# A change to a kernel

A Trainium2 kernel in raw Bass. Each change is traced through the code before it is run; then its result is given, and at the end why.

## The inputs

From the reference program:

~~~python
D_MODEL = 1024
BATCH = 1
SEQ = 256
DEPTH = 1
CHUNK = 64
POOL_GROUPS = 4
POOL_WINDOWS = (2, 4, 8, 16)
POOL_WIDTH = D_MODEL // 2
POOL_GROUP_DIM = POOL_WIDTH // POOL_GROUPS
SB_HEAD_DIM = 64
SB_HEADS = D_MODEL // 128
SB_WIDTH = SB_HEADS * SB_HEAD_DIM
SB_BLOCK = 128
MEM_LEN = 256
X_HEADS = 4
X_HEAD_DIM = D_MODEL // 16
X_WIDTH = X_HEADS * X_HEAD_DIM
N_BRANCHES = 3
D_FF = -(-8 * D_MODEL // (3 * 256)) * 256
RMS_EPS = 1e-6
IN_WIDTH = POOL_WIDTH + 3 * SB_WIDTH + X_WIDTH + N_BRANCHES * D_MODEL
HEAD_DIM = 64
MOBA_HEADS = 8
MOBA_BLOCK = 256
MOBA_TOPK = 3
DSA_HEADS = 8
DSA_MAX_TOPK = 256
IDX_HEADS = 8
IDX_DIM = 64
N_GROUPS = 4
EXPERTS_PER_GROUP = 8
N_EXPERTS = N_GROUPS * EXPERTS_PER_GROUP
EXPERT_TOPK = 2
EXPERT_FF = 512
DISPATCH_BLOCK = 256
Q_CHUNK = 128
ROPE_THETA = 10000.0
NEG = -1e30
MOBA_WIDTH = MOBA_HEADS * HEAD_DIM
DSA_WIDTH = DSA_HEADS * HEAD_DIM
IDX_SCALE = (IDX_HEADS * IDX_DIM) ** -0.5
IN_COLS = sum(IN_SIZES)
def setup_inputs(seed=0):
    out = dict(first_inputs(seed))
    for name, value in second_inputs(seed + 1).items():
        if name != "x":
            out[name + "_2"] = value
    return out
def setup_inputs(seed=0):
    import zlib
    import numpy as np
    out = dict(_drawn_inputs(seed))
    spreads = {}
    factors = {'pool_scale': 2.792,
     'norm_mem': 6.942,
     'norm_ffn_post': 3.063,
     'g_mix_2': 4.26,
     'g_ffn_2': 4.033,
     'b_group_2': 8.0,
     'b_expert_2': 16.01,
     'g_final_2': 8.093}
    for name, (base, spread) in spreads.items():
        noise = np.random.default_rng([zlib.crc32(name.encode()), seed]).standard_normal(out[name].shape)
        drawn = base * np.exp(spread * noise) if base else spread * noise
        out[name] = __import__('jax').numpy.asarray(drawn.astype(out[name].dtype))
    for name, factor in factors.items():
        out[name] = (out[name] * factor).astype(out[name].dtype)
    return out
~~~

## The kernel

This version passes the check below. Parts that the changes do not touch are left out, as marked.

~~~python
import numpy as np
import concourse.bass as bass
from concourse import mybir
F32 = mybir.dt.float32
F32R = mybir.dt.float32r
I32 = mybir.dt.int32
ACT = mybir.ActivationFunctionType
ALU = mybir.AluOpType
AX = mybir.AxisListType
P = 128
T = 256
TB = T // P
D = 1024
KC = D // P
DH = 64
HEADS = 8
X_HEADS = 4
FF = 2816
UNIT = 2048
UC = 256
# ... lines 21 to 26 stand in the diff
EFF = 512
SLOTS = 32
QUAD = 4
WINDOWS = (2, 4, 8, 16)
# ... lines 31 to 37 stand in the diff
TABLE_W = _at
def make_table():
    t = np.zeros((P, TABLE_W), np.float32)
    def put(name, value):
        a, b = TABLE[name]
        t[:, a:b] = value
    i, j = np.arange(P)[:, None], np.arange(P)[None, :]
    put("ident", i == j)
    put("later", i > j)
    put("before", i < j)
# ... lines 48 to 53 left out
    put("rotate", rot)
    put("keep", np.concatenate([i < j, np.ones((P, P)), i < j], 1))
    put("hide", np.where(np.concatenate([j <= i, np.ones((P, P), bool), j <= i], 1), 0.0, NEG))
# ... lines 57 to 59 left out
    put("sin", np.tile(np.sin(ang), (1, 2)))
    put("slot", np.arange(SLOTS)[None, :])
    put("rev", EXPERTS - np.arange(EXPERTS)[None, :])
    put("revg", GROUPS - np.arange(GROUPS)[None, :])
# ... lines 64 to 76 left out
def unit_plan(a):
    units = []
    def add(name, w, c0, kc=KC, cols=UC, k0=0, **more):
        src = w[k0 * P:(k0 + kc) * P, c0:c0 + cols].rearrange("(c p) n -> p c n", p=P)
# ... lines 81 to 97 left out
    def add_down(i):
        src = down[i * UC:(i + 1) * UC, :].rearrange("(c p) n -> p c n", p=P)
# ... lines 100 to 107 left out
    src = w2.rearrange("(c p) n -> p c n", p=P)
    units.append(dict(name="kiwi", kc=KC, cols=136, form="K",
                      src=[(0, DH, src[:, :, 3584:3584 + DH]), (DH, 136, src[:, :, 3584:3656])]))
# ... lines 111 to 125 left out
def step_plan(units):
# ... lines 127 to 181 left out
    assert not waiting
# ... lines 183 to 209 left out
def layers_kernel(nc, a, table, windows, out):
# ... lines 211 to 216 left out
    at = base
    def put(name, shape, dt):
        nonlocal at
        t = nc.alloc_sbuf_tensor_at(name, shape, dt, offset=at)
        at += -(-4 * int(np.prod(shape[1:])) // 32) * 32
        return t
    SLOT_B = 4 * UNIT
    arena_at = at
    arena = put("arena", [P, 12, UNIT], F32)
    ring = arena[:, 1:4, :]
    split_at = at
    w_hi = put("w_hi", [P, 3, UNIT], F32R)
    w_lo = put("w_lo", [P, 3, UNIT], F32R)
    split_end = at
    x_at = at
    x_hi = put("x_hi", [P, KC, T], F32R)
    x_lo = put("x_lo", [P, KC, T], F32R)
    o_at = at
    o_hi = put("o_hi", [P, 10, T], F32R)
    o_lo = put("o_lo", [P, 10, T], F32R)
# ... lines 237 to 242 stand in the diff
    stat = put("stat", [P, 8, 8], F32)
    sq_part = put("sq_part", [P, TB, 4], F32)
    minus_half = put("minus_half", [P, TB], F32)
    w_route = put("w_route", [P, KC, 36], F32)
    b_route = put("b_route", [P, 36], F32)
    softmax = put("softmax", [P, 16], F32)
    index_w = put("index_w", [P, TB, 8], F32)
    best8 = put("best8", [P, TB, 8], F32)
    passes_i = put("passes_i", [P, 1], I32)
    assert at <= nc.sbuf_usable_end, (at, nc.sbuf_usable_end)
    def const(name):
        lo, hi = TABLE[name]
        return tab[:, lo:hi]
    ident = const("ident")
# ... lines 257 to 259 left out
    def temp(name, shape, dt=F32, at_=None):
        nonlocal where
        if at_ is None:
            at_ = where
            where += 4 * int(np.prod(shape[1:]))
            assert where <= temp_end, name
        return nc.alloc_sbuf_tensor_at(name, shape, dt, offset=at_)
# ... lines 267 to 278 left out
    win = temp("win", [P, 4, CAUSAL], at_=arena_at)
    pool_w_sb = temp("pool_w_sb", [P, 4, P])
    mixed = temp("mixed", [P, 4, T], at_=gates_at + 16384 + 1024)
    x_f = temp("x_f", [P, KC, T], at_=gates_at)
    rstd_row = temp("rstd_row", [P, T], at_=arena_at + 6144)
    junk = temp("junk", [P, D], at_=temp_at)
    mem_tok = temp("mem_tok", [P, TB, D], at_=gates_at + 8192)
    rows = temp("rows", [36, P], at_=gates_at + 16384 + 5120)
    y_tok = temp("y_tok", [P, TB, D], at_=gates_at + 8192)
# ... lines 288 to 290 left out
    kb, qb = (temp(n, [P, 4, T]) for n in ("kb", "qb"))
    vb = temp("vb", [P, TB, 512])
    ki = temp("ki", [P, T])
    score = temp("score", [P, CAUSAL])
    work = temp("work", [P, CAUSAL])
    qi, ka, qa = (temp(n, [P, 4, T]) for n in ("qi", "ka", "qa"))
    va = temp("va", [P, TB, 512])
    assert where == arena_at + 10 * SLOT_B
    gates2 = temp("gates2", [P, 16, T])
# ... lines 300 to 305 stand in the diff
        nonlocal mo
        size = -(-4 * int(np.prod(shape[1:])) // 32) * 32
        if where is None:
            where = mo
            mo += size
        assert mo <= split_end, name
        return nc.alloc_sbuf_tensor_at(name, shape, dt, offset=where)
    assert o_end - o_at >= 16384 + 4096
    y_quad = moe("y_quad", [P, D], where=o_at + 16384)
# ... lines 315 to 323 stand in the diff
    gate_e = moe("gate_e", [P, TB, EXPERTS])
    rank = moe("rank", [P, TB, EXPERTS])
    slot_no = moe("slot_no", [P, SLOTS])
    one_hot = moe("one_hot", [P, TB, P])
    gated_hot = moe("gated_hot", [P, TB, P])
    gate_T = moe("gate_T", [P, T])
    xg = moe("xg", [P, KC, P])
    silu_e = moe("silu_e", [P, P])
    hid = moe("hid", [P, P])
    hid_T = moe("hid_T", [P, P])
    ps = nc.alloc_psum_tensor("ps", [P, 8, 512], F32)
# ... lines 335 to 339 left out
        bank = {"g": 0, "u": 1}.get(x["name"], turn % 2)
# ... lines 341 to 347 left out
    even_w, odd_w = ([slots(s, b) for s, b in zip(at3, (KC, KC, 4))] for at3 in SLOT_OF)
    third_w = [t[:, :, :].rearrange("p s (c n) -> p (s c) n", c=b // 2) for t, b in zip(third, (KC, KC, 4))]
    def sem(name):
        return nc.alloc_semaphore(name)
    landed = [sem(f"unit_landed{i}") for i in range(3)]
    hi_ready, lo_ready = sem("w_hi_ready"), sem("w_lo_ready")
    unit_done = sem("unit_done")
    out_act, out_dve = sem("unit_out_act"), sem("unit_out_dve")
    in_mem, in_rows, in_ident, in_table, in_win, in_mix = (
        sem(f"in_{n}") for n in ("mem", "rows", "ident", "table", "windows", "mix"))
    in_x = [sem("in_x0"), sem("in_x1")]
    in_gain = [sem("in_gain0"), sem("in_gain1")]
    h_ready, sq_ready, y_half, sq_half = sem("h_ready"), sem("sq_part_ready"), sem("ffn_y_half"), sem("ffn_sq_half")
    row_done, f_ready, xh_ready, x_ready = sem("rstd_row_done"), sem("x_f_ready"), sem("x_hi_ready"), sem("x_ready")
    half_ready, sig_ready = sem("minus_half_ready"), sem("gate_sigmoid")
    row_kept, gate2_scaled = sem("row_kept"), sem("gate2_scaled")
    gate_out, up_out = sem("ffn_gate_out"), sem("ffn_up_out")
    sum_ready, sum_hi, n3_ready = sem("merge_sum_ready"), sem("merge_hi"), sem("n3_ready")
    hg_ready, route_T, route_out = sem("hg_ready"), sem("route_T"), sem("route_out")
    vec_T = sem("vec_T")
    sq_done, mean_done, root_done, norm_T = (sem(n) for n in ("sq_done", "mean_done", "rstd_done", "norm_T"))
    pool_w, pool_mixed, pool_p, pool_out = (sem(n) for n in ("pool_w", "pool_mixed", "pool_p", "pool_out"))
    z_done, prep_done, exp_done, mid_ready, mid_done, expo_ready, a_done, right_ready, o_done, pair_out = (
        sem(n) for n in ("z_done", "prep_done", "exp_done", "mid_ready", "mid_done", "expo_ready", "a_done",
                         "right_ready", "o_done", "pair_out"))
    merged_ready = sem("merged_ready")
    act_hi, act_ready = sem("ffn_act_hi"), sem("ffn_act_ready")
# ... lines 375 to 381 stand in the diff
    in_third3 = [sem(f"third_w{n}_in") for n in (1, 3, 2)]
    route_in, route_exp = sem("route_in"), sem("route_exp")
    xg_part, hot_part, slot_moved = sem("xg_part"), sem("hot_part"), sem("slot_moved")
    hot_ready, xg_done, xg_ready, gt_done, gt_ready = (sem(n) for n in ("hot_ready", "xg_done", "xg_ready",
                                                                        "gt_done", "gt_ready"))
    e_w1 = sem("e_w1")
    e_up, e_silu, e_hid, e_T, e_hidT, e_y, e_yA, e_yD = (sem(n) for n in (
        "e_up", "e_silu", "e_hid", "e_T", "e_hidT", "e_y", "e_y_act", "e_y_dve"))
    comb_done, comb_added = sem("comb_done"), [sem("comb_added0"), sem("comb_added1")]
    fin_ready, fin_out = sem("final_ready"), sem("final_out")
    def landings(u):
        return 16 * sum(len(units[v]["src"]) for v in range(u % 3, u + 1, 3))
# ... lines 394 to 416 left out
    norm_event, post_event, moe_event, last_event = (0, 1, 3, 5), (2, 4), 6, 7
# ... lines 418 to 427 left out
    def _(sp):
        def load(u):
# ... lines 430 to 432 left out
            dst = ring[:, u % 3, 0:kc * cols].rearrange("p (c n) -> p c n", c=kc)
            for c0, c1, src in units[u]["src"]:
                sp.dma_start(dst[:, :, c0:c1], src).then_inc(landed[u % 3], 16)
        for tb in range(TB):
# ... lines 437 to 445 left out
        with sp.Fori(2, NF - 1) as i:
            addresses = [sp.snap(i * UC), sp.snap(i * UC + FF), sp.snap(i * 2 - 2)]
            freed = [sp.snap(i * 3 + (S2 - 3 + j - 2)) for j in range(3)]
            for j in range(3):
                s = (S2 + j) % 3
                sp.wait_ge(lo_ready, freed[j])
                if j < 2:
                    dst = ring[:, s, :].rearrange("p (c n) -> p c n", c=KC)
                    src = up_v[:, :, bass.ds(addresses[j], UC)]
                else:
                    dst = ring[:, s, :].rearrange("p (c n) -> p c n", c=2)
                    src = down_v[:, bass.ds(addresses[j], 2), :]
                sp.dma_start(dst, src).then_inc(landed[s], 16)
# ... lines 459 to 461 left out
        def expert_load(e, places, which, landing):
            src = sources[which][:, bass.ds(e, 1), :, :].rearrange("p e c n -> p (e c) n")
            sp.dma_start(places[which], src).then_inc(landing, 16)
# ... lines 465 to 500 left out
        for tb in range(TB):
            sp.wait_ge(fin_ready, tb + 1)
            sp.dma_start(out[0, P * tb:P * tb + P, :], n3[:, tb, :]).then_inc(fin_out, 16)
        sp.wait_ge(fin_out, 32)
    @block.gpsimd
    def _(pool):
# ... lines 507 to 520 left out
        def add_up(layer):
            g, n, u0 = ((gates, 8, first["merge"]), (gates2, 8, second_merge))[layer]
            for j in range(4):
                for b in (1, 2)[:2 - layer]:
                    u = u0 + (4 + 2 * j + b - 1 if layer == 0 else 4 + j)
                    total = g[:, 2 * j:2 * j + 2, :].rearrange("p a b -> p (a b)")
# ... lines 527 to 529 left out
                    nc.gpsimd.tensor_tensor(total, total, part, ALU.add).then_inc(sum_ready, 1)
# ... lines 531 to 533 left out
        for c0, n, w, b in ((0, GROUPS, "w_group_2", "b_group_2"), (GROUPS, EXPERTS, "w_expert_2", "b_expert_2")):
            pool.dma_start(w_route[:, :, c0:c0 + n], a[w][0].rearrange("(c p) n -> p c n", p=P))\
                .then_inc(in_route, 16)
            pool.dma_start(b_route[:, c0:c0 + n], a[b][0].partition_broadcast(P)).then_inc(in_route, 16)
# ... lines 538 to 555 left out
    def _(pe):
        mm = nc.tensor.matmul
# ... lines 558 to 579 left out
        def dense(x, bank, hi, lo, part_ready=None):
# ... lines 581 to 636 left out
        def row(n):
            pe.wait_ge(root_done, norm_event[n] + 1)
            for tb in range(TB):
                scale = stat[:, norm_event[n], 6 + tb:7 + tb].to_broadcast([P, P])
# ... lines 641 to 648 left out
        def norm(n):
# ... lines 650 to 658 left out
            if n == 0:
                pe.wait_ge(in_rows, 80)
                nc.tensor.transpose(ps[:, 7, 0:36], rows[:, :], ident[0:36, 0:36]).then_inc(vec_T, 1)
# ... lines 662 to 678 left out
        def middle(k, lo):
# ... lines 680 to 682 left out
            m, src = ps[:, (6, 2)[k % 2], :], prob_b[k % 2]
            if kind(k) == "sb":
                later = const("later")
# ... lines 686 to 712 left out
        def route_logits(r):
            pe.wait_ge(route_out, r + 1)
            if r == 0:
                pe.wait_ge(in_route, 64)
# ... lines 717 to 722 left out
        for step, *arg in plan:
# ... lines 724 to 744 left out
            elif step == "pool_window":
# ... lines 746 to 748 left out
                for g in range(4):
                    dst = ps[:, 6, T * g:T * g + T] if g < 2 else ps[:, 7, T * (g - 2):T * (g - 2) + T]
# ... lines 751 to 754 left out
            elif step == "pool_mix":
                pe.wait_ge(pool_mixed, 1)
                pe.wait_ge(in_mix, 16)
                for g in range(4):
                    dst = ps[:, 6, T * g:T * g + T] if g < 2 else ps[:, 7, T * (g - 2):T * (g - 2) + T]
# ... lines 760 to 785 left out
            elif step == "rope":
# ... lines 787 to 791 left out
                mm(ps[:, 7, 0:n], const("rotate"), prob_b[r % 2][:, 0:n], start=True, stop=True)\
                    .then_inc(rot_done, 1)
            elif step == "index":
                pe.wait_ge(rope_done, 3)
                for i in (arg[0], arg[0] + 1):
# ... lines 797 to 800 left out
                    mm(ps[:, bank, 0:P], q[:, 0:P], kk[:, 0:P], start=True, stop=True)
                    mm(ps[:, bank, P:CAUSAL], q[:, P:T], kk, start=True, stop=True).then_inc(ix_z, 1)
            elif step == "route":
# ... lines 804 to 807 left out
                for tb in range(TB):
                    for c in range(2):
                        last = nc.tensor.transpose(ps[:, 2 + r, T * c + P * tb:T * c + P * tb + P],
                                                   n3[:, tb, UC * r + P * c:UC * r + P * c + P], ident)
                last.then_inc(route_T, 1)
            elif step == "memory":
                if arg[0] == 0:
                    row(1)
            elif step in ("finish", "topk", "select", "sigmoid"):
                pass
# ... lines 818 to 830 stand in the diff
            if not looped:
                pe.wait_ge(n3_ready, 2)
# ... lines 833 to 839 stand in the diff
            for tb in range(TB):
                last = nc.tensor.transpose(ps[:, 0, P * tb:P * tb + P], gated_hot[:, tb, :], ident)
            last.then_inc(gt_done, 1)
            pe.wait_ge(xg_part, q + 1)
            pe.wait_ge(xg_ready, q + 1)
            for e in range(QUAD):
                if looped:
                    places, landing = (even_w, odd_w)[e % 2], landed_w[e % 2]
# ... lines 848 to 852 left out
                done = pe.snap(e0 + e) if looped else e
                for n in range(2):
                    pe.wait_ge(landing[n], arrived)
                    for c in range(KC):
                        for g in range(4):
                            last = mm(ps[SLOTS * g:SLOTS * g + SLOTS, 4 + e % 2, P * n:P * n + P],
                                      xg[:, c, SLOTS * e:SLOTS * e + SLOTS], places[n][:, c, P * g:P * g + P],
                                      start=c == 0, stop=c == KC - 1, tile_position=(0, SLOTS * g))
                    last.then_inc((e_w1, e_up)[n], 1)
                pe.wait_ge(e_hid, done + 1)
                nc.tensor.transpose(ps[:, 6, 0:P], hid[:, :], ident).then_inc(e_T, 1)
# ... lines 864 to 885 left out
    def _(act):
        chain = [0]
        fn = nc.scalar.activation
        def link(ins):
            chain[0] += 1
            ins.then_inc(act_chain, 1)
            act.wait_ge(act_chain, chain[0])
        nc.scalar.add_instruction(mybir.InstLoadActFuncSet(act_func_set_id=EXP_AND_LN, ins=[], outs=[],
                                                           name=nc.get_next_instruction_name()))
        act.dma_start(ident, table[:, 0:P]).then_inc(in_ident, 16)
# ... lines 896 to 906 left out
        def split_one(u):
# ... lines 908 to 912 left out
            fn(w_hi[:, u % 3, 0:n], ring[:, u % 3, 0:n], ACT.Copy).then_inc(hi_ready, 1)
        def split_ffn(i, j):
# ... lines 915 to 920 left out
            fn(w_hi[:, s, :], ring[:, s, :], ACT.Copy).then_inc(hi_ready, 1)
        copies = {"mk": mk, "q": q1, "k": k1, "xq": xq}
        tokens = {"mv": mv, "p": p_tok, "v": v1, "vb": vb, "va": va}
        def evacuate(u):
# ... lines 925 to 928 left out
            if name in copies:
                scale = 0.125 if name in ("q", "xq") else 1.0
                dst = copies[name][:, 2 * j:2 * j + 2, :].rearrange("p a b -> p (a b)")
                fn(dst, full, ACT.Copy, scale=scale).then_inc(out_act, 1)
            elif name in tokens:
                dst = tokens[name]
# ... lines 935 to 937 left out
                else:
                    for tb in range(TB):
                        ins = fn(dst[:, tb, UC * j:UC * j + UC], full[:, UC * tb:UC * tb + UC], ACT.Copy,
                                 scale=stat[:, norm_event[3], 6 + tb:7 + tb])
                        link(ins) if tb == 0 else ins.then_inc(out_act, 1)
            elif name in ("gate", "gate2"):
                dst = (gates if name == "gate" else gates2)[:, 2 * j:2 * j + 2, :]
                fn(dst.rearrange("p a b -> p (a b)"), full, ACT.Copy).then_inc(out_act, 1)
            elif name == "kiwi":
                act.wait_ge(sq_done, 4)
                link(fn(score_b[0][0:8, 0:T], full[0:8, T:2 * T], ACT.Copy, scale=512.0 ** -0.5))
                fn(prob_b[0][:, 0:T], full[:, 0:T], ACT.Copy).then_inc(out_act, 1)
            elif name in ROPED:
# ... lines 951 to 953 left out
                fn(prob_b[r % 2][:, :], full, ACT.Copy).then_inc(out_act, 1)
            else:
                raise ValueError(name)
        def squares(event, src, ready, junk=junk):
# ... lines 958 to 961 left out
        def norm_hi(n, g):
            act.wait_ge(f_ready, 4 * n + g + 1)
            fn((x_hi, o_hi)[n][:, 2 * g:2 * g + 2, :].rearrange("p a b -> p (a b)"),
               x_f[:, 2 * g:2 * g + 2, :].rearrange("p a b -> p (a b)"), ACT.Copy).then_inc(xh_ready, 1)
        def column_squares(src, j, count, junk=junk):
# ... lines 967 to 970 left out
        def scores(k):
            s = k % 2
            if kind(k) == "sb":
# ... lines 974 to 978 left out
                fn(score_b[s][:, 0:CAUSAL], score_b[s][:, 0:CAUSAL], ACT.Ln, bias=1.0).then_inc(exp_done, 1)
            else:
                act.wait_ge(prep_done, k - 7)
                scale = 1.0 if kind(k) == "x" else 0.125
                c = (0, T, 2 * T) if kind(k) == "x" else (0, P, CAUSAL)
                src = ps[:, 4 + s, :] if kind(k) == "x" else score_b[s]
# ... lines 985 to 989 left out
        def middle(k):
            if k >= 12:
                act.wait_ge(mid_done, k + 1)
                fn(right_b[k % 2][:, 0:CAUSAL], ps[:, (6, 2)[k % 2], 0:CAUSAL], ACT.Copy).then_inc(right_ready, 1)
            if kind(k) == "sb":
                act.wait_ge(expo_ready, k + 1)
                fn(right_b[k % 2][:, 0:CAUSAL], expo_b[k % 2][:, 0:CAUSAL], ACT.Exp).then_inc(a_done, 1)
        used = 0
        for step, *arg in plan:
# ... lines 999 to 1010 left out
            elif step == "residual":
# ... lines 1012 to 1023 left out
                for g in range(4):
                    act.wait_ge(norm_T, 4 * n + g + 1)
                    for c in (2 * g, 2 * g + 1):
                        ins = fn(x_hi[:, c, :], ps[:, 2 + g, T * (c % 2):T * (c % 2) + T], ACT.Copy,
                                 scale=vec[:, gain_at[n] + c:gain_at[n] + c + 1])
# ... lines 1029 to 1051 left out
            elif step == "sigmoid":
# ... lines 1053 to 1056 left out
                for b, j in arg[1]:
                    part = g[:, 8 * b + 2 * j:8 * b + 2 * j + 2, :].rearrange("p a b -> p (a b)")
                    fn(part, part, ACT.Sigmoid).then_inc(sig_ready, 1)
            elif step == "finish":
# ... lines 1061 to 1063 left out
                fn(x_hi[:, 2 * j:2 * j + 2, :].rearrange("p a b -> p (a b)"),
                   g[:, 2 * j:2 * j + 2, :].rearrange("p a b -> p (a b)"), ACT.Copy).then_inc(sum_hi, 1)
# ... lines 1066 to 1077 left out
            elif step == "index":
                for i in (arg[0], arg[0] + 1):
# ... lines 1080 to 1082 left out
                    fn(score_b[i % 2][:, 0:CAUSAL], ps[:, 4 + i % 2, 0:CAUSAL], ACT.Relu).then_inc(ix_relu, 1)
            elif step == "ffn":
                def gate(i):
                    act.wait_ge(gate_out, i + 1)
                    fn(silu_g[:, :], silu_g[:, :], ACT.Silu).then_inc(out_act, 1)
                def triple(i):
                    for j in range(3):
                        split_ffn(i, j)
                        if j == 0:
                            gate(i)
                for j in range(2):
                    split(G0 + j + 2)
                    if j == 0:
                        gate(0)
                ffn_loop(act, triple)
# ... lines 1098 to 1106 stand in the diff
        def quad_body(q):
            e0 = act.snap(q * QUAD) if not isinstance(q, int) else 0
            act.wait_ge(xg_done, q + 1)
            fn(xg[:, 0:4, :].rearrange("p a b -> p (a b)"), ps[:, 2, :], ACT.Copy).then_inc(xg_part, 1)
            act.wait_ge(gt_done, q + 1)
            fn(gate_T[:, :], ps[:, 0, 0:T], ACT.Copy).then_inc(gt_ready, 1)
            for e in range(QUAD):
                act.wait_ge(e_up, e0 + (e + 1))
                fn(silu_e[:, :], ps[:, 4 + e % 2, 0:P], ACT.Silu).then_inc(e_silu, 1)
                act.wait_ge(e_y, e0 + (e + 1))
                for g in (0, 1):
                    fn(y_quad[SLOTS * e:SLOTS * e + SLOTS, UC * g:UC * g + UC],
                       ps[SLOTS * g:SLOTS * g + SLOTS, 7, 0:UC], ACT.Copy).then_inc(e_yA, 1)
# ... lines 1120 to 1122 left out
        with act.Fori(1, n_pass * (EXPERTS // QUAD)) as q:
            quad_body(q)
        act.wait_ge(comb_done, n_pass * (EXPERTS // QUAD * TB))
        squares(last_event, h, lambda tb: act.wait_ge(comb_added[tb], n_pass * (EXPERTS // QUAD)), y_quad)
    @block.vector
    def _(dve):
        chain = [0]
        v = nc.vector
        def link(ins):
            chain[0] += 1
            ins.then_inc(dve_chain, 1)
            dve.wait_ge(dve_chain, chain[0])
# ... lines 1135 to 1139 left out
        def split_one(u):
            n = units[u]["kc"] * units[u]["cols"]
            dve.wait_ge(hi_ready, u + 1)
            v.tensor_tensor(w_lo[:, u % 3, 0:n], ring[:, u % 3, 0:n], w_hi[:, u % 3, 0:n].bitcast(F32),
                            ALU.subtract).then_inc(lo_ready, 1)
# ... lines 1145 to 1176 left out
        def norm_lo(n, g):
# ... lines 1178 to 1180 left out
            v.tensor_tensor(flat(lo[:, part, :]), flat(x_f[:, part, :]), flat(hi[:, part, :]).bitcast(F32),
                            ALU.subtract).then_inc(x_ready, 1)
# ... lines 1183 to 1185 left out
        def post(n):
# ... lines 1187 to 1189 left out
            else:
                dve.wait_ge(unit_done, G0 + 3 * NF)
                dve.wait_ge(in_gain[1], 16)
                for i, tb in enumerate((1, 0)):
                    if i:
                        dve.wait_ge(sq_half, 2)
                    for half in range(2):
                        v.tensor_tensor(y_tok[:, tb, 512 * half:512 * half + 512], ps[:, 4 + 2 * tb + half, :],
                                        gain_rows[1][:, 512 * half:512 * half + 512], ALU.mult).then_inc(y_half, 1)
# ... lines 1199 to 1209 left out
            for g in range(6):
                if g < 4:
                    cols = slice(UC * g, UC * g + UC)
                    for tb in range(TB):
                        v.scalar_tensor_tensor(h[:, tb, cols], y_tok[:, tb, cols],
                                               stat[:, post_event[n], 6 + tb:7 + tb], h[:, tb, cols], ALU.mult,
                                               ALU.add).then_inc(h_ready, 1)
# ... lines 1217 to 1221 left out
        def maxima(k):
            kd, z, s = kind(k), ps[:, 4 + k % 2, :], k % 2
            dve.wait_ge(z_done, k + 1)
            if kd != "sb":
# ... lines 1226 to 1228 left out
                else:
                    hide = const("hide") if kd == "moba" else score[:, :]
# ... lines 1231 to 1235 left out
                v.tensor_scalar(softmax[:, 8 * s:8 * s + 2], softmax[:, 8 * s + 4:8 * s + 6],
                                -1.0 if kd == "x" else -0.125, None, ALU.mult).then_inc(prep_done, 1)
        def take_middle(k):
            m = ps[:, (6, 2)[k % 2], :]
            dve.wait_ge(mid_done, k + 1)
            if kind(k) == "sb":
                v.tensor_tensor(expo_b[k % 2][:, 0:CAUSAL], expo_b[k % 2][:, 0:CAUSAL], m[:, 0:CAUSAL],
                                ALU.subtract).then_inc(expo_ready, 1)
# ... lines 1244 to 1246 left out
        def take_pair(k):
            if k % 2:
# ... lines 1249 to 1251 left out
                v.tensor_tensor(o_lo[:, c, :], o, o_hi[:, c, :].bitcast(F32), ALU.subtract).then_inc(pair_out, 1)
        def weights(k):
            kd, z, s = kind(k), ps[:, 4 + k % 2, :], k % 2
            dve.wait_ge(exp_done, k + 1)
            if kd == "sb":
# ... lines 1257 to 1259 left out
                v.tensor_tensor(soft, soft, const("keep"), ALU.mult).then_inc(mid_ready, 1)
# ... lines 1261 to 1267 left out
        def keep_past(k):
            if kind(k) == "sb":
                dve.wait_ge(a_done, k + 1)
                right = right_b[k % 2][:, 0:CAUSAL]
                v.tensor_tensor(right, right, const("keep"), ALU.mult).then_inc(right_ready, 1)
        def merge(u):
# ... lines 1274 to 1278 left out
            v.tensor_tensor(part, part, ps[:, bank_of[u], :], ALU.mult).then_inc(out_dve, 1)
        def finish(j, layer):
            count = 4 * layer + j + 1
            dve.wait_ge(sum_hi, count)
            v.tensor_tensor(flat(x_lo[:, 2 * j:2 * j + 2, :]), flat((gates, gates2)[layer][:, 2 * j:2 * j + 2, :]),
                            flat(x_hi[:, 2 * j:2 * j + 2, :]).bitcast(F32), ALU.subtract).then_inc(merged_ready, 1)
        roped = {"qi": qi, "kb": kb, "qb": qb, "ka": ka, "qa": qa}
        def rope(r, u):
# ... lines 1287 to 1289 left out
            dst = ki[:, :] if r == 0 else flat(roped[name][:, 2 * units[u]["j"]:2 * units[u]["j"] + 2, :])
            link(v.tensor_tensor(expo_b[s][:, 0:n], prob_b[s][:, 0:n], const("cos")[:, 0:n], ALU.mult))
            dve.wait_ge(rot_done, r + 1)
            link(v.tensor_tensor(right_b[s][:, 0:n], ps[:, 7, 0:n], const("sin")[:, 0:n], ALU.mult))
            v.tensor_tensor(dst, expo_b[s][:, 0:n], right_b[s][:, 0:n], ALU.add).then_inc(rope_done, 1)
        def ffn():
            def gate(i, done):
# ... lines 1297 to 1299 left out
                v.tensor_tensor(halves(silu_g[:, :]), halves(ps[:, 0, :]), row_twice, ALU.mult).then_inc(gate_out, 1)
            def up(i, done):
                dve.wait_ge(unit_done, done)
                v.tensor_tensor(halves(act_f[:, :]), halves(ps[:, 1, :]), row_twice, ALU.mult).then_inc(out_dve, 1)
                dve.wait_ge(out_dve, i + (outs(G0 - 1, True) + 1))
                dve.wait_ge(out_act, i + (outs(G0 - 1, False) + 1))
                v.tensor_tensor(act_f[:, :], act_f[:, :], silu_g[:, :], ALU.mult).then_inc(up_out, 1)
                dve.wait_ge(up_out, i + 1)
            def parts(i):
# ... lines 1309 to 1311 left out
                v.tensor_tensor(lo, act_f[:, :], hi.bitcast(F32), ALU.subtract).then_inc(act_ready, 1)
# ... lines 1313 to 1331 left out
        v.memset(ones[:, :], 1.0).then_inc(dve_chain, 1)
        chain[0] += 1
        used = 0
        for step, *arg in plan:
# ... lines 1336 to 1375 left out
            elif step == "unit":
# ... lines 1377 to 1395 left out
                elif units[u]["name"] == "out2":
# ... lines 1397 to 1405 left out
                    v.tensor_tensor(n3[:, :, UC * j:UC * j + UC], part, gain, ALU.mult).then_inc(hg_ready, 1)
            elif step == "pool_mix":
                dve.wait_ge(pool_p, 1)
                for g in range(4):
                    src = ps[:, 6 + g // 2, T * (g % 2):T * (g % 2) + T]
# ... lines 1411 to 1431 left out
            elif step == "route":
                r = arg[0]
                dve.wait_ge(route_T, r + 1)
# ... lines 1435 to 1437 left out
            elif step == "index":
                for i in (arg[0], arg[0] + 1):
                    dve.wait_ge(ix_relu, i + 1)
                    for tb, (c0, c1) in enumerate(columns):
                        w, src = index_w[:, tb, i:i + 1], score_b[i % 2][:, c0:c1]
                        if i == 0:
                            ins = v.tensor_scalar(score[:, c0:c1], src, w, None, ALU.mult)
                        else:
                            ins = v.scalar_tensor_tensor(score[:, c0:c1], src, w, score[:, c0:c1], ALU.mult, ALU.add)
                        link(ins) if tb == 0 else ins.then_inc(ix_acc, 1)
                    dve.wait_ge(ix_acc, i + 1)
                if arg[0] == 6:
                    link(v.tensor_tensor(work[:, :], score[:, :], const("hide"), ALU.add))
            elif step == "topk":
                for tb, (c0, c1) in enumerate(columns):
                    link(v.max(best8[:, tb, :], work[:, c0:c1]))
                    link(v.match_replace(work[:, c0:c1], best8[:, tb, :], work[:, c0:c1], TAKEN))
            elif step == "select":
# ... lines 1456 to 1461 stand in the diff
        dve.wait_ge(in_route, 64)
        for tb in range(TB):
            link(v.scalar_tensor_tensor(logits[:, tb, :], ps[:, 6 + tb, 0:36], stat[:, moe_event, 6 + tb:7 + tb],
# ... lines 1465 to 1517 stand in the diff
            v.tensor_copy(passes_i[:, :], r_s[:, 8, 1:2]).then_inc(passes_ready, 1)
            dve.wait_ge(passes_ready, 1)
        def quad_body(q, i, again=None):
            looped = not isinstance(q, int)
            e0 = dve.snap(q * QUAD) if looped else 0
            at_e = dve.snap(i * QUAD) if looped else i * QUAD
            slots = slot_no[:, :].unsqueeze(1).to_broadcast([P, QUAD, SLOTS])
            if again is not None:
                dve.wait_ge(slot_moved, again)
            for tb in range(TB):
                mine = rank[:, tb, bass.ds(at_e, QUAD)].unsqueeze(2).to_broadcast([P, QUAD, SLOTS])
# ... lines 1529 to 1534 stand in the diff
                ins = v.tensor_tensor(gated_hot[:, tb, :].rearrange("p (e s) -> p e s", e=QUAD), hot, gate, ALU.mult)
            ins.then_inc(hot_ready, 1)
            if not looped:
                count_passes()
            dve.wait_ge(xg_done, q + 1)
            v.tensor_copy(flat(xg[:, 4:8, :]), ps[:, 3, :]).then_inc(xg_ready, 1)
            for e in range(QUAD):
                done = dve.snap(e0 + (e + 1)) if looped else e + 1
                dve.wait_ge(e_silu, done)
                v.tensor_tensor(hid[:, :], silu_e[:, :], ps[:, 4 + e % 2, P:2 * P], ALU.mult).then_inc(e_hid, 1)
# ... lines 1545 to 1550 left out
            for tb in range(TB):
                dve.wait_ge(comb_done, q * 2 + (tb + 1))
                for half in range(2):
                    part = h[:, tb, 512 * half:512 * half + 512]
                    ins = v.tensor_tensor(part, part, ps[:, 2 * tb + half, :], ALU.add)
# ... lines 1556 to 1558 left out
        with dve.Fori(1, EXPERTS // QUAD) as i:
            quad_body(i, i)
        n_pass = dve.value_load(passes_i[0:1, 0:1], min_val=1, max_val=T // SLOTS)
        with dve.If(n_pass > 1):
            with dve.Fori(1, n_pass) as again:
                v.tensor_scalar(slot_no[:, :], slot_no[:, :], float(SLOTS), None, ALU.add).then_inc(slot_moved, 1)
# ... lines 1565 to 1568 left out
        for tb in range(TB):
# ... lines 1570 to 1573 left out
        for tb in range(TB):
# ... lines 1575 to 1597 left out
~~~

## The check

Each version is built for the chip and then run in the instruction-level simulator with its race detector on. The run must end, and the outputs must be finite and agree with the reference within bounds. A version can fail by a data race, a semaphore race, a deadlock, NaN or inf, wrong values, a read of memory that it has not written, or a refusal by the build. The simulator fills memory that was never written with NaN and refuses most reads of bytes that still belong to an earlier tile.

## Change 1, to the kernel above

~~~diff
--- before.py
+++ after.py
@@ -21,6 +21,7 @@
 EPS = 1e-6
 NEG = -1e30
 TAKEN = -3e38
+PAD = -2.5e38
 TOPK = T // 4
 GROUPS, PER_GROUP = 4, 8
 EXPERTS = GROUPS * PER_GROUP
@@ -31,7 +32,7 @@
 CAUSAL = P + T
 TABLE = {}
 _at = 0
-for _name, _n in (("ident", P), ("later", P), ("before", P), ("rotate", P), ("keep", CAUSAL), ("hide", CAUSAL),
+for _name, _n in (("ident", P), ("before", P), ("later", P), ("rotate", P), ("keep", CAUSAL), ("hide", CAUSAL),
                   ("cos", 2 * T), ("sin", 2 * T), ("slot", SLOTS), ("rev", EXPERTS), ("revg", GROUPS), ("steps", 8)):
     TABLE[_name] = (_at, _at + _n)
     _at += _n
@@ -237,6 +238,7 @@
     o_end = at
     h = put("h", [P, TB, D], F32)
     gain_rows = [put(f"gain_row{i}", [P, D], F32) for i in range(2)]
+    tab_at = at
     tab = put("tab", [P, TABLE_W], F32)
     vec = put("vec", [P, 36], F32)
     ones = put("ones", [P, P], F32)
@@ -300,6 +302,8 @@
     third = [nc.alloc_sbuf_tensor_at(f"third_w{n}", [P, 2, UNIT], F32, offset=o)
              for n, o in ((1, x_at), (3, split_at), (2, split_at + 2 * SLOT_B))]
     n3 = nc.alloc_sbuf_tensor_at("n3", [P, TB, D], F32, offset=o_at)
+    assert TABLE["sin"][1] - TABLE["later"][0] == TB * D
+    n3g = nc.alloc_sbuf_tensor_at("n3g", [P, TB, KC, P], F32, offset=tab_at + 4 * TABLE["later"][0])
     n3T = nc.alloc_sbuf_tensor_at("n3T", [P, KC, T], F32, offset=o_at + 8192)
     mo = split_at + 4 * SLOT_B
     def moe(name, shape, dt=F32, where=None):
@@ -315,9 +319,9 @@
     logits = moe("logits", [P, TB, 36])
     exp_in = moe("exp_in", [P, TB, 36])
     exp_out = moe("exp_out", [P, TB, 36])
-    masked_e = moe("masked_e", [P, TB, EXPERTS])
-    pick = moe("pick", [P, TB, EXPERTS])
-    pick_one = moe("pick_one", [P, TB, EXPERTS])
+    masked_e = moe("masked_e", [P, TB, EXPERTS + 6])
+    left_e = moe("left_e", [P, TB, EXPERTS + 6])
+    top2 = moe("top2", [P, TB, 8])
     pick_g = moe("pick_g", [P, TB, GROUPS])
     r_s = moe("r_s", [P, 16, TB])
     chosen = moe("chosen", [P, TB, EXPERTS])
@@ -375,7 +379,7 @@
     rot_done, rope_done, wi_T = sem("rot_done"), sem("rope_done"), sem("wi_out")
     ix_z, ix_relu, ix_acc = sem("index_z"), sem("index_relu"), sem("index_acc")
     act_chain, dve_chain = sem("act_chain"), sem("dve_chain")
-    in_route = sem("in_route")
+    in_route, count_done = sem("in_route"), sem("count_done")
     logit_done, route_sel, rank_done, passes_ready = (sem(n) for n in ("logit_done", "route_sel", "rank_done",
                                                                        "passes_ready"))
     landed_w = [[sem(f"{parity}_w{n}") for n in (1, 3, 2)] for parity in ("even", "odd")]
@@ -818,13 +822,14 @@
             else:
                 raise ValueError(step)
         route_logits(3)
+        for _ in range(16):
+            mm(ps[:, 2, 0:P], ones[:, :], ident, start=True, stop=True)
         pe.wait_ge(route_sel, 1)
-        before = const("before")
-        mm(ps[:, 1, 0:EXPERTS], before, chosen[:, 0, :], start=True, stop=True)
-        mm(ps[:, 1, EXPERTS:2 * EXPERTS], before, chosen[:, 1, :], start=True, stop=False)
-        mm(ps[:, 1, EXPERTS:2 * EXPERTS], ones[:, :], chosen[:, 0, :], start=False, stop=True)
+        mm(ps[:, 1, 0:2 * EXPERTS], const("before"), chosen[:, :, :].rearrange("p b e -> p (b e)"), start=True,
+           stop=False)
+        mm(ps[:, 1, EXPERTS:2 * EXPERTS], ones[:, :], chosen[:, 0, :], start=False, stop=True).then_inc(rank_done, 1)
         mm(ps[:, 1, 64:64 + EXPERTS], ones[:, :], chosen[:, 0, :], start=True, stop=False)
-        mm(ps[:, 1, 64:64 + EXPERTS], ones[:, :], chosen[:, 1, :], start=False, stop=True).then_inc(rank_done, 1)
+        mm(ps[:, 1, 64:64 + EXPERTS], ones[:, :], chosen[:, 1, :], start=False, stop=True).then_inc(count_done, 1)
         def quad_body(q):
             looped = not isinstance(q, int)
             e0 = pe.snap(q * QUAD) if looped else 0
@@ -833,7 +838,7 @@
             pe.wait_ge(hot_part, q * 2 + 2)
             for c in range(KC):
                 for tb in range(TB):
-                    last = mm(ps[:, 2 + c // 4, P * (c % 4):P * (c % 4) + P], n3[:, tb, c:D:KC],
+                    last = mm(ps[:, 2 + c // 4, P * (c % 4):P * (c % 4) + P], n3g[:, tb, c, :],
                               one_hot[:, tb, :], start=tb == 0, stop=tb == 1)
             last.then_inc(xg_done, 1)
             pe.wait_ge(hot_ready, q + 1)
@@ -1098,9 +1103,9 @@
                 split(S2 + 3 * (NF - 1) + 2)
                 used = G0 + 3 * NF
         act.wait_ge(root_done, moe_event + 1)
-        act.wait_ge(route_T, 4)
         for tb in range(TB):
-            fn(n3[:, tb, :], n3[:, tb, :], ACT.Copy, scale=stat[:, moe_event, 6 + tb:7 + tb]).then_inc(n3_ready, 1)
+            fn(n3g[:, tb, :, :], n3[:, tb, :].rearrange("t (p c) -> t c p", c=KC), ACT.Copy,
+               scale=stat[:, moe_event, 6 + tb:7 + tb]).then_inc(n3_ready, 1)
         act.wait_ge(route_in, 1)
         fn(exp_out[:, :, :].rearrange("p a b -> p (a b)"), exp_in[:, :, :].rearrange("p a b -> p (a b)"), ACT.Exp)\
             .then_inc(route_exp, 1)
@@ -1456,6 +1461,9 @@
                 link(v.tensor_scalar(score[:, :], work[:, :], TAKEN / 2, NEG, ALU.is_gt, ALU.mult))
                 link(v.tensor_tensor(score[:, :], score[:, :], const("hide"), ALU.add))
         dve.wait_ge(hg_ready, 4)
+        v.memset(masked_e[:, :, EXPERTS:], PAD)
+        v.memset(top2[:, :, :], PAD)
+        link(v.tensor_scalar(slot_no[:, :], const("slot"), 1.0, None, ALU.add))
         dve.wait_ge(sq_ready, 8)
         gather_squares(moe_event, 4)
         dve.wait_ge(logit_done, 1)
@@ -1465,53 +1473,48 @@
                                         b_route[:, :], ALU.mult, ALU.add))
         def wide(x, n):
             return x.unsqueeze(2).to_broadcast([P, TB, n])
-        def per_token(x, n):
-            return x.unsqueeze(1).to_broadcast([P, TB, n])
         def tt(dst, a_, b_, op):
             link(v.tensor_tensor(dst, a_, b_, op))
-        def biggest(dst, src, n):
-            link(v.tensor_reduce(dst, src, AX.X, ALU.max))
-        def first_of(dst, src, top, rev, n, place):
-            tt(dst, src, wide(top, n), ALU.is_equal)
-            tt(dst, dst, per_token(rev, n), ALU.mult)
-            biggest(place, dst, n)
-            tt(dst, dst, wide(place, n), ALU.is_equal)
-        gmax, place, gsum, best, second, total, share = (r_s[:, i, :] for i in range(7))
+        gmax, place, gsum, _, _, total, share = (r_s[:, i, :] for i in range(7))
         lg, le = logits[:, :, 0:GROUPS], logits[:, :, GROUPS:36]
-        biggest(gmax, lg, GROUPS)
+        link(v.tensor_reduce(gmax, lg, AX.X, ALU.max))
+        tt(pick_g[:, :, :], lg, wide(gmax, GROUPS), ALU.is_equal)
+        tt(pick_g[:, :, :], pick_g[:, :, :], const("revg").unsqueeze(1).to_broadcast([P, TB, GROUPS]), ALU.mult)
+        link(v.tensor_reduce(place, pick_g[:, :, :], AX.X, ALU.max))
+        tt(pick_g[:, :, :], pick_g[:, :, :], wide(place, GROUPS), ALU.is_equal)
+        link(v.tensor_scalar(pick_g[:, :, :], pick_g[:, :, :], 1.0, -NEG, ALU.subtract, ALU.mult))
+        own = pick_g[:, :, :].unsqueeze(3).to_broadcast([P, TB, GROUPS, PER_GROUP])
+        real = masked_e[:, :, 0:EXPERTS]
+        tt(real.rearrange("p b (g e) -> p b g e", g=GROUPS), le.rearrange("p b (g e) -> p b g e", g=GROUPS), own,
+           ALU.add)
+        for tb in range(TB):
+            link(v.max(best8[:, tb, :], masked_e[:, tb, 0:EXPERTS]))
+        link(v.tensor_copy(top2[:, :, 0:2], best8[:, :, 0:2]))
+        for tb in range(TB):
+            link(v.match_replace(left_e[:, tb, :], top2[:, tb, :], masked_e[:, tb, :], TAKEN))
+        v.tensor_scalar(chosen[:, :, :], left_e[:, :, 0:EXPERTS], TAKEN / 2 + PAD / 2, None, ALU.is_lt)\
+            .then_inc(route_sel, 1)
+        dve.wait_ge(route_sel, 1)
         tt(exp_in[:, :, 0:GROUPS], lg, wide(gmax, GROUPS), ALU.subtract)
-        first_of(pick_g[:, :, :], lg, gmax, const("revg"), GROUPS, place)
-        own = pick_g[:, :, :].unsqueeze(3).to_broadcast([P, TB, GROUPS, PER_GROUP])
-        dst, hidden = (t[:, :, :].rearrange("p b (g e) -> p b g e", g=GROUPS) for t in (masked_e, pick))
-        tt(dst, le.rearrange("p b (g e) -> p b g e", g=GROUPS), own, ALU.mult)
-        link(v.tensor_scalar(hidden, own, 1.0, -NEG, ALU.subtract, ALU.mult))
-        tt(dst, dst, hidden, ALU.add)
-        biggest(best, masked_e[:, :, :], EXPERTS)
-        v.tensor_tensor(exp_in[:, :, GROUPS:36], masked_e[:, :, :], wide(best, EXPERTS), ALU.subtract)\
+        v.tensor_tensor(exp_in[:, :, GROUPS:36], real, wide(best8[:, :, 0], EXPERTS), ALU.subtract)\
             .then_inc(route_in, 1)
-        first_of(chosen[:, :, :], masked_e[:, :, :], best, const("rev"), EXPERTS, place)
-        link(v.scalar_tensor_tensor(masked_e[:, :, :], chosen[:, :, :], 2 * NEG, masked_e[:, :, :], ALU.mult,
-                                    ALU.add))
-        biggest(second, masked_e[:, :, :], EXPERTS)
-        first_of(pick_one[:, :, :], masked_e[:, :, :], second, const("rev"), EXPERTS, place)
-        v.tensor_tensor(chosen[:, :, :], chosen[:, :, :], pick_one[:, :, :], ALU.add).then_inc(route_sel, 1)
-        dve.wait_ge(route_sel, 1)
-        link(v.tensor_scalar(slot_no[:, :], const("slot"), 1.0, None, ALU.add))
-        dve.wait_ge(route_exp, 1)
-        link(v.tensor_reduce(gsum, exp_out[:, :, 0:GROUPS], AX.X, ALU.add))
-        link(v.reciprocal(gsum, gsum))
-        link(v.tensor_reduce(total, exp_out[:, :, GROUPS:36], AX.X, ALU.add))
-        link(v.reciprocal(total, total))
-        tt(gate_e[:, :, :], exp_out[:, :, GROUPS:36], wide(total, EXPERTS), ALU.mult)
-        tt(gate_e[:, :, :], gate_e[:, :, :], chosen[:, :, :], ALU.mult)
-        link(v.tensor_reduce(share, gate_e[:, :, :], AX.X, ALU.add))
-        link(v.reciprocal(share, share))
-        tt(share, share, gsum, ALU.mult)
-        tt(gate_e[:, :, :], gate_e[:, :, :], wide(share, EXPERTS), ALU.mult)
         dve.wait_ge(rank_done, 1)
         link(v.scalar_tensor_tensor(flat(rank[:, :, :]), ps[:, 1, 0:2 * EXPERTS], 1.0, flat(chosen[:, :, :]), ALU.add,
                                     ALU.mult))
+        def gate_weights():
+            dve.wait_ge(route_exp, 1)
+            link(v.tensor_reduce(gsum, exp_out[:, :, 0:GROUPS], AX.X, ALU.add))
+            link(v.reciprocal(gsum, gsum))
+            link(v.tensor_reduce(total, exp_out[:, :, GROUPS:36], AX.X, ALU.add))
+            link(v.reciprocal(total, total))
+            tt(gate_e[:, :, :], exp_out[:, :, GROUPS:36], wide(total, EXPERTS), ALU.mult)
+            tt(gate_e[:, :, :], gate_e[:, :, :], chosen[:, :, :], ALU.mult)
+            link(v.tensor_reduce(share, gate_e[:, :, :], AX.X, ALU.add))
+            link(v.reciprocal(share, share))
+            tt(share, share, gsum, ALU.mult)
+            tt(gate_e[:, :, :], gate_e[:, :, :], wide(share, EXPERTS), ALU.mult)
         def count_passes():
+            dve.wait_ge(count_done, 1)
             link(v.tensor_reduce(r_s[:, 8, 0:1], ps[:, 1, 64:64 + EXPERTS], AX.X, ALU.max))
             link(v.tensor_scalar(exp_in[:, 0, 0:8], const("steps"), r_s[:, 8, 0:1], None, ALU.is_lt))
             link(v.tensor_reduce(r_s[:, 8, 1:2], exp_in[:, 0, 0:8], AX.X, ALU.add))
@@ -1529,6 +1532,8 @@
                 hot = one_hot[:, tb, :].rearrange("p (e s) -> p e s", e=QUAD)
                 v.tensor_tensor(hot, slots, mine, ALU.is_equal).then_inc(hot_part, 1)
                 dve.wait_ge(hot_part, q * 2 + (tb + 1))
+            if not looped:
+                gate_weights()
             for tb in range(TB):
                 hot = one_hot[:, tb, :].rearrange("p (e s) -> p e s", e=QUAD)
                 gate = gate_e[:, tb, bass.ds(at_e, QUAD)].unsqueeze(2).to_broadcast([P, QUAD, SLOTS])
~~~

### Trace

1. The diff, hunk by hunk.
- `PAD = -2.5e38` is added.
- The table order becomes ident, before, later, rotate, keep, hide, cos, sin.
- `tab_at` is recorded, and `n3g` [P,2,8,128] F32 is placed over `tab` from `later` to the end of `sin`.
- `masked_e` becomes [P,2,38]. `left_e` [P,2,38] and `top2` [P,2,8] replace `pick` and `pick_one`.
- Semaphore `count_done` is added.
- PE gets 16 extra matmuls into bank 2. The rank matmuls are merged and `rank_done` moves two matmuls earlier. The last matmul increments `count_done`. The xg matmuls read `n3g`.
- ACT drops `wait_ge(route_T, 4)` and writes scaled rows to `n3g` instead of back to `n3`.
- DVE memsets the pads and sets `slot_no` early. Selection uses max and match_replace. The gate arithmetic moves into `gate_weights()`, and `count_passes` waits on `count_done`.

2. Table order. `TABLE` offsets come from the loop, and both `put` and `const` use those offsets. `ident` stays at 0:128, so `act.dma_start(ident, table[:, 0:P])` is still right. Columns from `later` to `sin` are 128+128+384+384+512+512 = 2048 = TB·D, so the assertion holds.

3. Does `n3g` overwrite constants still needed? `ident` and `before` lie below it, and `slot`, `rev`, `revg`, `steps` lie above. `later`, `rotate`, `keep`, `hide`, `cos` and `sin` belong to the attention and rope steps. ACT writes only after `act.wait_ge(root_done, moe_event + 1)`. That root rests on DVE's `gather_squares(moe_event, 4)`, issued after `hg_ready` 4, hence after the `out2` units, which consume the attention results. DVE's own reads of `hide`, `keep`, `cos` and `sin` come earlier in its stream. PE's reads of `rotate` and `later` feed `rot_done` and `mid_done`, which DVE has waited for. The printed reads are all ordered.

4. Layout of `n3g`. The source `"t (p c) -> t c p"` with c=8 gives n3g[tb,c,p] = n3[8p+c]. The old operand `n3[:, tb, c:D:KC]` held element 8p+c, so the values agree. PE waits `n3_ready` 2 before reading.

5. The removed `route_T` wait. It protected `n3` from being scaled in place while PE still transposed it. ACT now only reads `n3`. The write of `n3` by DVE precedes `hg_ready` 4 and then the root. This removal leaves no hazard.

6. New early DVE writes. The `moe` area starts at `split_at + 4 * SLOT_B`, which is `w_lo` slots 1 and 2. Could PE still be reading `w_lo` when `masked_e`, `top2` and `slot_no` are written? `dve.wait_ge(hg_ready, 4)` comes first, and those four increments follow evacuation of the four `out2` results, so PE has finished them. The two unlinked memsets precede the linked `slot_no` instruction; VectorE is strict FIFO, and the link wait comes before any reader.

7. Space. `masked_e` and `left_e` take 320 bytes each and `top2` takes 64, together 704. The three old tiles took 768. The area shrinks.

8. Selection values. `pick_g` becomes 0 for the chosen group and −1e30 elsewhere. Adding it leaves the chosen group's eight logits exact and makes the others −1e30. `v.max` over 32 columns returns those eight in order. `top2` then holds two real values and six PADs. `match_replace` over 38 columns marks two real entries and the six pads, and a tie between the two best uses two distinct positions. The threshold is −1.5e38 − 1.25e38 = −2.75e38: TAKEN at −3e38 is below it and −1e30 is not. `chosen` therefore has two ones per token, and every constant is finite in fp32.

9. Gate arithmetic. `exp_in` is `real` minus the best value, so other groups go to exp(−1e30) = 0. `gate_weights()` waits `route_exp` 1 before reading `exp_out`, and runs before `gate_e` is read in the first quad. `count_passes`, which overwrites `exp_in[:, 0, 0:8]`, comes after it, so ACT's read of `exp_in` is complete.

10. Extra matmuls into `ps[:, 2, 0:P]`. Does anyone still read bank 2? The r=0 transpose went to bank 2, and `route_logits(3)` waits `route_out` 4, so DVE has evacuated it. The next bank 2 use is PE's own xg matmul with start=True. `ones` and `ident` are written long before. This closes.

11. Rank values. The first matmul covers bank 1 columns 0:64 with start=True and sets those bits. The second adds `ones`ᵀ·chosen0 to 32:64. For the sums on a chip, a missing stop on 0:32 does not matter, because `last_mm` acts as 0x0. The third starts at 64:96 and clears the bits of the whole bank, but not its data. Since 0:64 is not accumulated again, the sums are right.

12. Order around bank 1. PE issues:
   - columns 0:64;
   - columns 32:64, `.then_inc(rank_done, 1)`;
   - columns 64:96, start=True;
   - columns 64:96, `.then_inc(count_done, 1)`.

   DVE issues `dve.wait_ge(rank_done, 1)` and then reads `ps[:, 1, 0:2 * EXPERTS]`. Does anything place the last two matmuls before that read? `rank_done` fires on completion of the second matmul. DVE waits on `count_done` only in `count_passes`, later in `quad_body(0)`. Does anything place them after the read? PE waits for nothing between the second and third matmul. The two sides are therefore unordered.

13. Do disjoint columns excuse it? Both sides use bank 1 on all 128 partitions, so all four quadrants are shared. The Trainium skill's page on PSUM states that a TensorE write and a VectorE read in one bank × quadrant at the same time raise PSUM_COLLISION even at disjoint columns, and that the guard must be by bank × quadrant. The old code incremented `rank_done` on the last of all bank 1 matmuls. DVE has two `exp_in` instructions before its wait, which may hide the overlap in time, but they create no ordering.

14. Remaining places. ACT reads banks 2 and 0 in the first quad only after `xg_done` and `gt_done`. The count read of 64:96 waits `count_done`. PE's later combine into bank 1 comes after expert results that DVE evacuates after `count_passes`. No wait can be met by a foreign increment, and no cycle appears: `count_done` needs only `route_sel`.

15. Weighing. Values, space, selection, overlay and waits hold up. The one fault is the unordered pair in bank 1: DVE's rank read after `rank_done` against PE's two count matmuls. It exists on every schedule as a missing order, though timing may keep the accesses apart. The forecast is that the race detector reports a PSUM bank conflict there. The remaining chance of a pass rests on the check comparing bytes only or the matmuls ending first.

Verdict before the run: it fails with a data race (chance of passing: 27 in 100).

### Result

The version failed with a data race.

~~~text
PsumBankConflict: PSUM bank conflict (core 0): DVE READ(ps) and the earlier PE WRITE(ps) both use PSUM bank 1, partitions 0-31, and nothing orders them: the earlier instruction is PE instruction #4710 and engine DVE is only synchronized with PE instructions through #4708.
Prior Instruction I-4811 :  PE Matmult out=[dt.float32@ps_set+576:[[4096, 128], [1, 32]]] in=[dt.float32@chosen_124_set+32:[[64, 128], [1, 32]], dt.float32@ones_61_set:[[128, 128], [1, 128]]] start_tensor_calc=False stop_tensor_calc=True tile_size=(128, 128) tile_position=(0, 0)  update:S[count_done]++1
Current Instruction I-7603 : DVE TensorScalarPtr wait:S[rank_done]>=1 out=[dt.float32@rank_126_set:[[64, 128], [1, 64]]] in=[dt.float32@ps_set+512:[[4096, 128], [1, 64]], 1, dt.float32@chosen_124_set:[[64, 128], [1, 64]]] op0=AluOpType.add reverse0=False op1=AluOpType.mult reverse1=False apply_transpose=False is_tensor_scalar_addr=False is_scalar_tensor_tensor=True is_tensor_tensor_scan=False negate_second_output=False  update:S[dve_chain]++1
~~~

## Trying a fix

Step 12 found it: PE #4710, the matmul at ps+576 that increments `count_done`, follows #4708, through which `rank_done` synchronizes DVE. The read I-7603 at ps+512 shares bank 1 with it. The counts need a bank of their own: bank 5, freed by `route_out` 4.

~~~diff
--- before.py
+++ after.py
@@ -829,6 +829,6 @@
            stop=False)
         mm(ps[:, 1, EXPERTS:2 * EXPERTS], ones[:, :], chosen[:, 0, :], start=False, stop=True).then_inc(rank_done, 1)
-        mm(ps[:, 1, 64:64 + EXPERTS], ones[:, :], chosen[:, 0, :], start=True, stop=False)
-        mm(ps[:, 1, 64:64 + EXPERTS], ones[:, :], chosen[:, 1, :], start=False, stop=True).then_inc(count_done, 1)
+        mm(ps[:, 5, 64:64 + EXPERTS], ones[:, :], chosen[:, 0, :], start=True, stop=False)
+        mm(ps[:, 5, 64:64 + EXPERTS], ones[:, :], chosen[:, 1, :], start=False, stop=True).then_inc(count_done, 1)
         def quad_body(q):
             looped = not isinstance(q, int)
@@ -1516,5 +1516,5 @@
         def count_passes():
             dve.wait_ge(count_done, 1)
-            link(v.tensor_reduce(r_s[:, 8, 0:1], ps[:, 1, 64:64 + EXPERTS], AX.X, ALU.max))
+            link(v.tensor_reduce(r_s[:, 8, 0:1], ps[:, 5, 64:64 + EXPERTS], AX.X, ALU.max))
             link(v.tensor_scalar(exp_in[:, 0, 0:8], const("steps"), r_s[:, 8, 0:1], None, ALU.is_lt))
             link(v.tensor_reduce(r_s[:, 8, 1:2], exp_in[:, 0, 0:8], AX.X, ALU.add))
~~~

Bank 1 then holds only the ranks, and no PE write to it follows `rank_done` until the combine. Bank 5 last held the r=3 transposes, likely evacuated before `route_out` 4, which PE awaits. Its next write, expert 1, follows `xg_ready` 1, which DVE issues after the linked count read. No semaphore count or space changes. The remaining risk is a left-out reader of bank 5, or a later fault so far hidden. Chance of passing: 86 in 100.

The patched version passed the check.

The run confirms that the bank 1 order was the only fault the check reports; it was not made on a chip. The patch cures the fault and keeps the early `rank_done` and the overlap of count matmuls with the rank read. That `route_out` 4 frees bank 5 is taken partly from left-out lines. Putting `dve.wait_ge(count_done, 1)` before the rank read would also mend it, giving up that overlap.

## Why change 1 failed

The deciding rule is stated in the Trainium skill's PSUM page and applied by the race detector: accesses by two engines must be ordered per bank and 32-partition quadrant, whatever the columns. Before the change `rank_done` sat on the last of the bank 1 matmuls, so its wait covered them all.

A chip would be exposed too: that page reports PSUM_COLLISION and mostly wrong read data for accesses that overlap in time. Whether they would overlap here was not run.

The trace in hindsight. The forecast before the first run was right. Steps 12 and 13 decided it: step 12 found no wait on either side, and step 13 refused disjoint columns as an excuse. The byte sums of step 7 recount to 704 against 768, and the threshold of step 8 to −2.75e38. Steps 3 and 10 lean partly on left-out lines: the full list of table readers, the instruction that increments `root_done`, and the evacuation behind `route_out`. The patched version keeps the `n3g` overlay, the dropped `route_T` wait, the padded selection and the 16 extra matmuls, and the check accepts them together. The message settles step 15's doubt: the detector does not compare bytes only.

To carry over. When a semaphore increment moves to an earlier matmul, list every later matmul into the same PSUM bank and quadrants and check that the waiting engine's access is ordered with each, even where the columns are disjoint.
